# A change to a kernel

A Trainium2 kernel in raw Bass. Each change is traced through the code before it is run; then its result is given, and at the end why.

## The inputs

From the reference program:

~~~python
D_MODEL = 2048
BATCH = 1
SEQ = 256
DEPTH = 2
N_A = DEPTH // 2
N_B = DEPTH - N_A
SSM_WIDTH = D_MODEL
SSM_GROUP = 16
SSM_GROUPS = SSM_WIDTH // SSM_GROUP
SSM_STATE = 64
N_HEADS = 16
N_KV = 4
HPG = N_HEADS // N_KV
HEAD_DIM = D_MODEL // N_HEADS
ATT_WIDTH = N_HEADS * HEAD_DIM
N_BRANCH = 3
CMP_LEN = 32
CMP_STRIDE = 16
SEL_LEN = 64
SEL_TOPK = 16
WINDOW = 512
WIN_QBLOCK = 128
SEL_QCHUNK = 32
SEL_BONUS = 1e3
NEG = -1e30
EPS = 1e-6
DEPTH_2 = 1
GDN_HEADS = 8
GDN_HEAD_DIM = 128
GDN_WIDTH = GDN_HEADS * GDN_HEAD_DIM
GDN_CONV = 4
GDN_CHUNK = 64
MOBA_HEADS = 8
MOBA_HEAD_DIM = 128
MOBA_WIDTH = MOBA_HEADS * MOBA_HEAD_DIM
MOBA_BLOCK = 256
MOBA_TOPK = 3
MOBA_Q_CHUNK = 16
REL_BUCKETS = 32
REL_MAX_DIST = 2048
D_FF = ((8 * D_MODEL // 3 + 255) // 256) * 256
PROJ_SPLITS = (GDN_WIDTH,) * 4 + (GDN_HEADS,) * 2 + (MOBA_WIDTH,) * 3 + (D_MODEL,) * 2
D_PROJ = sum(PROJ_SPLITS)
RMS_EPS = 1e-6
NEG_INF = -1e30
_drawn_inputs = setup_inputs
def setup_inputs(seed=0):
    out = dict(first_inputs(seed))
    for name, value in second_inputs(seed + 1).items():
        if name != "x":
            out[name + "_2"] = value
    return out
def setup_inputs(seed=0):
    import zlib
    import numpy as np
    out = dict(_drawn_inputs(seed))
    spreads = {}
    factors = {'norm_g': 8.0,
     'mod_b': 8.0,
     'ssm_lam_re': 8.0,
     'ssm_b_glu': 8.0,
     'kv_norm_g': 8.0,
     'kv_mod_b': 8.0,
     'cmp_pe': 8.0,
     'cmp_b1': 8.0,
     'cmp_b2': 26.499,
     'q_norm_w_2': 6.084,
     'k_norm_w_2': 5.703}
    for name, (base, spread) in spreads.items():
        noise = np.random.default_rng([zlib.crc32(name.encode()), seed]).standard_normal(out[name].shape)
        drawn = base * np.exp(spread * noise) if base else spread * noise
        out[name] = __import__('jax').numpy.asarray(drawn.astype(out[name].dtype))
    for name, factor in factors.items():
        out[name] = (out[name] * factor).astype(out[name].dtype)
    return out
~~~

## The kernel

This version passes the check below. Parts that the changes do not touch are left out, as marked.

~~~python
import math
from contextlib import ExitStack
import numpy as np
import concourse.bass as bass
import concourse.mybir as mybir
F32 = mybir.dt.float32
ALU = mybir.AluOpType
ACT = mybir.ActivationFunctionType
AX_X = mybir.AxisListType.X
ds = bass.ds
P = 128
T = 256
# ... lines 13 to 20 left out
STILES = G * N // P
SBLOCKS = STILES // 4
# ... lines 23 to 37 left out
COLS = [("final_g", 16), ("mix_g", 16), ("ffn_g", 16), ("conv_w", 96), ("q_norm", 1), ("k_norm", 1), ("o_norm", 1),
        ("c", 16), ("norm_g", 32), ("mod_b", 128), ("kv_norm_g", 16), ("ssm_d", 16), ("b_glu", 16),
# ... lines 40 to 56 left out
MIXED = ("u", "z", "glu", "out", "kv", "q")
# ... lines 58 to 60 left out
ROWS = ("mod0", "z")
# ... lines 62 to 76 left out
TURNS = {n: 4 * k for k, n in enumerate(m for m in MIXED if m not in ROWS)}
def build(nc, t):
    ctx = ExitStack()
    with ctx:
# ... lines 81 to 102 left out
        mod = sb("mod", [P, 128])
# ... lines 104 to 112 left out
        def col(name, lo=0, n=None):
            o, m = COL[name]
            return cols[:, o + lo:o + lo + (m - lo if n is None else n)]
# ... lines 116 to 119 left out
        def A(k, lo=0, n=512):
            return aux[:, 512 * k + lo:512 * k + lo + n]
# ... lines 122 to 125 left out
        SH0, SC0, GT0, KSH, KSC, SH1, SC1, GT1 = (mod[:, 16 * k:16 * k + 16] for k in range(8))
# ... lines 127 to 161 left out
        def stream_mod0(sp):
            for m in range(2):
                n, tile = mod0_slot(m)
                load(sp, n, 0, whole("mod", tile))
            for step in range(STEPS):
                for m in (2 * step + 2, 2 * step + 3):
                    if m < MOD0:
                        n, tile = mod0_slot(m)
                        load(sp, n, 0, whole("mod", tile))
# ... lines 171 to 174 left out
        def sp_u_rest(sp):
# ... lines 176 to 183 left out
            def pair_load(p):
                for x, (n, r) in enumerate(mod_slots("u", p // 2, p % 2)):
                    load(sp, n, r, whole("mod", 2 * PAIRS["u"] + 2 * p + x))
# ... lines 187 to 191 left out
                dense_load(p)
                pair_load(p)
        def stream_mixed(sp, name, src, mod_src):
            with sp.Fori(0, COUNT[name] // 8) as i:
                def rows(p):
                    for x, (n, r) in enumerate(mod_slots(name, i, p)):
                        load(sp, n, r, mod_src(i, 2 * PAIRS[name] + 2 * p + x))
                for p in range(2):
                    for k in (2 * p, 2 * p + 1):
                        n, r = place(name, i, k)
                        load(sp, n, r, src(i, k))
                        if k % 2 == 0:
                            rows(p)
        def tiles_of(name, count=SLOT):
            view = t["t_" + name]
            def src(i, k):
                from_ = view[k:k + 1] if isinstance(i, int) and i == 0 else view[ds(4 * i + k, 1)]
                return (lambda slot: slot[:, 0:count]), from_.rearrange("o p n -> (o p) n")
            return src
        def steps(eng, name, body, count=None):
            count = DENSE[name] if count is None else count
            if count // 4 > 1:
                with eng.Fori(0, count // 4) as i:
                    for k in range(4):
                        body(i, k)
            else:
                for k in range(count - count % 4):
                    body(0, k)
            for k in range(count - count % 4, count):
                body(0, k)
        def place(name, i, k):
            return (BASE[name] + 4 * (k // 2) + 3 * (k % 2), 2 * i) if name in MIXED else (BASE[name] + k, i)
        def mod_slots(name, i, k):
            if name == "u":
                return [(BASE[name] + 2 * k + x, i) for x in range(2)]
            return [(BASE[name] + 4 * k + (2 - x if name == "q" else 1 + x), 2 * i) for x in range(2)]
        def slot_ready(pe, name, i, k):
            n, r = place(name, i, k)
            wait_landed(pe, n, r)
            wait_free(pe, n, r)
            return n % RING
        def dense(pe, name, act, kd=KD, ready=None):
            def body(i, k):
                s = slot_ready(pe, name, i, k)
                w = ring[:, s, :].rearrange("p (j n) -> p j n", n=SLOT_COLS)
                for f in range(2):
                    for j in range(kd):
                        if ready and k == 0 and f == 0 and j % ready[2] == 0:
                            pe.wait_ge(ready[0], ready[1] + j // ready[2] + 1)
                        last = nc.tensor.matmul(bank[s][:, T * f:T * f + T], w[:, j, P * f:P * f + P], act[:, j, :],
                                                start=j == 0, stop=j == kd - 1)
                last.then_inc(products, 1)
            if name not in TURNS:
                steps(pe, name, body)
                return
            pairs = DENSE[name] // 2
            for m in range(DENSE[name]):
                body(m // 4, m % 4)
                if m % 2 == 0 and m:
                    mod_columns(pe, name, (m // 2 - 1) // 2, (m // 2 - 1) % 2)
            mod_columns(pe, name, (pairs - 1) // 2, (pairs - 1) % 2)
        def pe_u_tile(step, o):
            w = ring[:, slice_slot(step) % RING, 0:SLOT // 2].rearrange("p (j n) -> p j n", j=2)
            for j in range(2):
                last = nc.tensor.matmul(bank[o // 2][:, T * (o % 2):T * (o % 2) + T], w[:, j, P * o:P * o + P],
                                        hT[:, 2 * step + j, :], start=step == 0 and j == 0 and o % 2 == 0,
                                        stop=step == STEPS - 1 and j == 1 and o % 2 == 1)
            if step == STEPS - 1 and o % 2:
                last.then_inc(products, 1)
            elif o == 7:
                last.then_inc(slot_free[slice_slot(step) % RING], 1)
        def pe_u_rest(pe):
            for m in range(4):
                pe.wait_ge(u_in[m % 2], 16 * (m // 2 + 1))
                pe.wait_ge(u_drained, m + 1)
                w = U_ROOMS[m % 2].rearrange("p (j n) -> p j n", n=SLOT_COLS)
                for f in range(2):
                    for j in range(KD):
                        last = nc.tensor.matmul(bank[m][:, T * f:T * f + T], w[:, j, P * f:P * f + P], hT[:, j, :],
                                                start=j == 0, stop=j == KD - 1)
# ... lines 272 to 278 stand in the diff
                if m == 3:
                    act.nop().then_inc(slot_free[(BASE["u"] - 1) % RING], 1)
                act.wait_ge(params_in, 16 * N_PARAMS)
                nc.scalar.activation(u_all[:, 2 * m:2 * m + 2, :], bank[m % 4][:].rearrange("p (f n) -> p f n", f=2),
                                     ACT.Copy).then_inc(u_drained, 1)
        def dense_slot(pe, name, i, k, act, ready=None):
            s = slot_ready(pe, name, i, k)
            w = ring[:, s, :].rearrange("p (j n) -> p j n", n=SLOT_COLS)
            for f in range(2):
                for j in range(KD):
                    if ready and f == 0 and j % QUARTER == 0:
                        pe.wait_ge(ready[0], ready[1] + j // QUARTER + 1)
                    last = nc.tensor.matmul(bank[s][:, T * f:T * f + T], w[:, j, P * f:P * f + P], act[:, j, :],
                                            start=j == 0, stop=j == KD - 1)
            last.then_inc(products, 1)
        def dense_piece(s, act, first, count):
            w = ring[:, s, :].rearrange("p (j n) -> p j n", n=SLOT_COLS)
            for m in range(first, first + count):
                f, j = m // KD, m % KD
                last = nc.tensor.matmul(bank[s][:, T * f:T * f + T], w[:, j, P * f:P * f + P], act[:, j, :],
                                        start=j == 0, stop=j == KD - 1)
            if first + count == 2 * KD:
                last.then_inc(products, 1)
        def dense_rows(pe, name, act):
            def body(i, k):
                s = slot_ready(pe, name, i, k)
                w = ring[:, s, :].rearrange("p (j n) -> p j n", n=SLOT_COLS)
                for f in range(TT):
                    for j in range(KD):
                        last = nc.tensor.matmul(bank[s][:, T * f:T * f + T], act[:, j, P * f:P * f + P], w[:, j, :],
                                                start=j == 0, stop=j == KD - 1)
                last.then_inc(products, 1)
            steps(pe, name, body)
# ... lines 312 to 317 stand in the diff
            for n, r in slots:
                wait_landed(dve, n, r)
            s0, s1 = (n % RING for n, _ in slots)
            for j in range(KD):
                at = slice(SLOT_COLS * j, SLOT_COLS * j + SLOT_COLS)
                w, a = ring[:, s0:s1 + 1:s1 - s0, at], acc[:, k % 2]
                if j == 0:
                    nc.vector.tensor_scalar(a, w, c_act[:, j:j + 1], None, ALU.mult)
                else:
                    nc.vector.scalar_tensor_tensor(a, w, c_act[:, j:j + 1], a, ALU.mult, ALU.add)
                if j < KD - 1:
                    dve.drain()
            dve.drain().then_inc(acc_ready, 1)
            for s in (s0, s1):
# ... lines 332 to 338 stand in the diff
                for f in range(2):
                    last = nc.tensor.matmul(column(x, f), ACC[name][:, k % 2, x, P * f:P * f + P], ones[:, 0:1],
                                            start=True, stop=True)
            last.then_inc(acc_used, 1)
        def dve_mods(dve, name):
            with dve.Fori(0, 2) as i:
                for k in range(2):
                    mod_pair(dve, name, i, k)
            dve_mod_bias(dve, name)
# ... lines 348 to 354 stand in the diff
            for a in range(KD // 4):
                for q in range(4):
                    j = 4 * a + q
                    last = nc.tensor.matmul(out[32 * q:32 * q + 32, :], c_act[:, j:j + 1].to_broadcast([P, 32]), w[:, j, :],
                                            start=a == 0, stop=a == KD // 4 - 1)
            last.then_inc(rows_ready_m, 1)
        def mod_row_columns(stage, dst):
            for f in range(2):
                last = nc.tensor.matmul(dst[:, f:f + 1], stage[:, P * f:P * f + P], sel[:], start=True, stop=True)
            last.then_inc(cols_ready, 1)
        def product_ready(act, name, i, k):
            act.wait_ge(products, 4 * i + PBASE[name] + k + 1)
            act.wait_ge(params_in, 16 * N_PARAMS)
            n, r = place(name, i, k)
            return n % RING
        def loop_wait(act, sem, value):
            act.wait_ge(sem, value)
            act.wait_ge(params_in, 16 * N_PARAMS)
        def drain_to(act, name, dst, func=ACT.Copy, scale=1.0):
            def body(i, k):
                s = product_ready(act, name, i, k)
                at = slice(2 * k, 2 * k + 2) if isinstance(i, int) else ds(8 * i + 2 * k, 2)
                nc.scalar.activation(dst[:, at, :], bank[s][:].rearrange("p (f n) -> p f n", f=2), func,
                                     scale=scale).then_inc(slot_free[s], 1)
            steps(act, name, body)
        def wait_drained(eng, name):
            n = BASE[name] + COUNT[name] - 1
            eng.wait_ge(slot_free[n % RING], n // RING + 2)
        SQUARES = {"out": (1, B(1), None), "o": (9, B(0), B(3)), "out2": (17, B(1), None)}
        def act_mean_square(act, sq):
            act.wait_ge(x_ready, 1)
            nc.scalar.activation(sq, xT[:].rearrange("p j n -> p (j n)"), ACT.Square).then_inc(sq_ready, 1)
            act_root(act, 0)
        def act_root(act, k):
            act.wait_ge(ms_ready, k + 1)
            nc.scalar.activation(rstd[:], A(0, 0, T), ACT.Sqrt, scale=1.0 / D, bias=eps[:]).then_inc(std_ready, 1)
        def pe_mean_square(pe, sq):
            pe.wait_ge(sq_ready, 1)
            for j in range(KD):
                last = nc.tensor.matmul(A(0, 0, T), ones[:], sq[:, T * j:T * j + T], start=j == 0, stop=j == KD - 1)
            last.then_inc(ms_ready, 1)
        sq_sum = [W[:, 1024:1536], W[:, 1536:2048]]
        def pool_squares(pool, name):
            first, *rooms = SQUARES[name]
            rooms = [room for room in rooms if room is not None]
            pool.wait_ge(ms_ready, SUMS[name])
            pool.wait_ge(sq_ready, first + 1)
            for n in range(len(rooms)):
                nc.gpsimd.memset(sq_sum[n], 0.0)
            pool.drain()
            def body(i, k):
                pool.wait_ge(sq_ready, 4 * i + first + k + 1)
                for n, room in enumerate(rooms):
                    x = sq_sum[n].rearrange("p (f n) -> p f n", f=2)
                    nc.gpsimd.tensor_tensor(x, x, tiles(room)[:, ds(8 * i + 2 * k, 2), :], ALU.add)
                pool.drain().then_inc(sum_ready, 1)
            steps(pool, name, body, 8)
        SUMS = {"out": 1, "o": 2, "out2": 3}
        sum_ready = sem("sum_ready")
        def pe_residual(pe, name, act, ready):
            dense(pe, name, act, ready=ready)
            pe.wait_ge(sum_ready, 8 * SUMS[name])
            for n in range(1 if SQUARES[name][2] is None else 2):
                for f in range(2):
                    last = nc.tensor.matmul(A(n, 0, T), ones[:], sq_sum[n][:, T * f:T * f + T], start=f == 0, stop=f == 1)
            last.then_inc(ms_ready, 1)
        def act_residual(act, name, dst, k):
            first, sq, sq_gain = SQUARES[name]
            o = COL["final_g"][0]
            def body(i, k):
                s = product_ready(act, name, i, k)
                at = ds(8 * i + 2 * k, 2)
                to, from_ = dst[:, at, :], bank[s][:].rearrange("p (f n) -> p f n", f=2)
                if name == "out":
                    to = to.rearrange("p f (c s) -> p f s c", s=2)
                    from_ = bank[s][:].rearrange("p (f s c) -> p f s c", f=2, s=2)
                nc.scalar.activation(to, from_, ACT.Copy).then_inc(slot_free[s], 1)
                loop_wait(act, x_ready, 4 * i + first + k + 1)
                last = nc.scalar.activation(tiles(sq)[:, at, :], xT[:, at, :], ACT.Square)
                if sq_gain is not None:
# ... lines 435 to 564 left out
        def dve_residual(dve, name, out, gate):
            def body(i, k):
                if name in TURNS and k % 2 == 0:
# ... lines 568 to 581 left out
            if name in TURNS:
# ... lines 583 to 799 left out
        def act_start(act):
            for k in range(RING):
                act.nop().then_inc(slot_free[k], 1)
            act.wait_ge(cols_in, 48)
            nc.scalar.activation(c_act[:], col("c"), ACT.Silu).then_inc(c_ready, 1)
# ... lines 805 to 814 left out
        def pe_mod0(pe):
            pe.nop().then_inc(acc_used, 2)
# ... lines 817 to 852 left out
            pe.wait_ge(bT_kept, SBLOCKS)
# ... lines 854 to 862 left out
        def dve_norm0(dve, step):
# ... lines 864 to 866 left out
            nc.vector.tensor_tensor(SH0[:, at], A(1, first, 2), col("mod_b", first, 2), ALU.add)
            nc.vector.tensor_tensor(SC0[:, at], A(1, 16 + first, 2), col("mod_b", 16 + first, 2), ALU.add)
            dve.drain()
            nc.vector.scalar_tensor_tensor(gain[:, at], SC0[:, at], 1.0, col("norm_g", first, 2), ALU.add, ALU.mult)
# ... lines 871 to 907 left out
        bu_used = sem("bu_used")
# ... lines 909 to 926 left out
        def dve_ssm_params(dve):
            lr, li = col("lam_re"), col("lam_im")
# ... lines 929 to 983 left out
        def dve_ssm_matrices(dve):
# ... lines 985 to 1006 left out
            v.nop().then_inc(bb_ready, 1)
            scaled(CA_RE, CA_IM, C_RE, C_IM, t3, t2, lambda: dve_norm0(dve, 2))
        def pe_transposed(pe, b):
# ... lines 1010 to 1021 left out
            if b == SBLOCKS - 1:
# ... lines 1023 to 1027 left out
            dve.wait_ge(k0_ready, 1)
            nc.vector.tensor_copy(K0, A(2))
            dve.drain()
            nc.vector.tensor_tensor(K0, K0, A(3), ALU.subtract)
            dve.drain()
        def planes(x):
            return x.rearrange("p (k r n) -> p k r n", k=4, r=2)
        def both(x):
            return x.rearrange("p (k o n) -> p k o n", k=4, o=1).to_broadcast([P, 4, 2, P])
        def act_trig(act, b):
            act.wait_ge(frac_ready, b + 1)
            if b > 1:
                act.wait_ge(turned, b - 1)
                act.wait_ge(z_sined, b - 1)
            nc.scalar.activation(NSIN[b % 2], PH, ACT.Sin, scale=-TURN)
            nc.scalar.activation(COS[b % 2], PH, ACT.Sin, scale=TURN / 2)
            act.drain()
            nc.scalar.activation(COS[b % 2], COS[b % 2], ACT.Square)
            act.drain()
            nc.scalar.activation(COS[b % 2], COS[b % 2], ACT.Copy, scale=-2.0, bias=1.0).then_inc(trig_ready, 1)
        def z_place(b):
            m = b // 2
            i, k = m // 4, m % 4
            n, r = place("z", i, k)
            return i, k, n, m, *row_place(m)
        z_rows = bank[1][:]
        def row_place(m):
            return BASE["z"] + 4 * (m % 4 // 2) + 1 + m % 2, 2 * (m // 4)
        def act_ssm(act):
            def finish(b):
                act.wait_ge(ysum_ready, b + 1)
                nc.scalar.activation(u_all[:, b, :], u_all[:, b, :], ACT.Gelu_apprx_tanh).then_inc(y_kept, 1)
            for b in range(SBLOCKS):
                if b + 1 < SBLOCKS:
                    act_trig(act, b + 1)
                if b:
                    finish(b - 1)
                if b % 2:
                    i, k, n, m, row, turn = z_place(b)
                    s = product_ready(act, "z", i, k)
                    nc.scalar.copy(z_all[:, 2 * m:2 * m + 2, :],
                                   bank[s][:].rearrange("p (f n) -> p f n", f=2)).then_inc(slot_free[s], 1)
                    act.wait_ge(rows_ready_m, MOD0 + m + 1)
                    act.wait_ge(cols_ready, MOD0 + m)
                    nc.scalar.copy(rstd[:], z_rows[:, 0:SLOT_COLS]).then_inc(slot_free[row % RING], 1)
            finish(SBLOCKS - 1)
            act.drain()
            nc.scalar.activation(B(1), B(1), ACT.Silu).then_inc(z_kept, 1)
        def pe_ssm(pe):
            def inputs(b):
                pe.wait_ge(bu_used, b + 1)
                for r in range(2):
                    for s in range(2):
                        for k in range(4):
                            rows = slice(32 * k, 32 * k + 32)
                            at = P * (2 * s + r)
                            last = nc.tensor.matmul(A(k, P * r, P), BT[rows, b, at:at + P], u_all[rows, b, P * s:P * s + P],
                                                    start=s == 0, stop=s == 1)
                last.then_inc(bu_ready, 1)
            def outputs(b):
                pe.wait_ge(turned, b + 1)
                pe.wait_ge(z_sined, b + 1)
                if b:
                    pe.wait_ge(ysum_ready, b)
                y = bank[2][:, 0:T]
                zc, zs = planes(ZC), planes(ZS)
                for k in range(4):
                    rows = slice(32 * k, 32 * k + 32)
                    nc.tensor.matmul(y[rows, 0:P], K0[rows, 32 * b:32 * b + 32], u_all[rows, b, 0:P], start=True, stop=False)
                for m, (c, z, r) in enumerate(((CA_RE, zc, 0), (CA_RE, zs, 1), (CA_IM, zs, 0), (CA_IM, zc, 1))):
                    for k in range(4):
                        rows, at = slice(32 * k, 32 * k + 32), 32 * (4 * b + k)
                        nc.tensor.matmul(y[rows, 1:P], c[:, at:at + 32], z[:, k, r, 0:P - 1], start=False, stop=m == 3)
                for m, (c, z, r) in enumerate(((C_RE, zc, 0), (C_RE, zs, 1), (C_IM, zs, 0), (C_IM, zc, 1))):
                    for k in range(4):
                        rows, at = slice(32 * k, 32 * k + 32), 32 * (4 * b + k)
                        last = nc.tensor.matmul(y[rows, P:2 * P], c[:, at:at + 32], z[:, k, r, :], start=m == 0, stop=m == 3)
                last.then_inc(y_ready, 1)
            pe.wait_ge(u_drained, 8)
            inputs(0)
# ... lines 1108 to 1114 stand in the diff
                    slot_ready(pe, "z", i, k)
                dense_piece(n % RING, hT, KD * (b % 2), KD)
                if b % 2 == 0:
                    if m:
                        old, old_turn = row_place(m - 1)
                        wait_free(pe, old + RING, old_turn)
                        mod_row_columns(rstd[:], z_rows[:, 256 + 2 * m - 2:256 + 2 * m])
# ... lines 1122 to 1127 stand in the diff
        def dve_turns(dve, b):
            dve.wait_ge(turns_ready, b + 1)
            nc.vector.tensor_scalar(ROUNDED, PH, ROUND, ROUND, ALU.add, ALU.subtract).then_inc(rounded, 1)
        def dve_ssm(dve):
            v = nc.vector
            def finish(b):
                dve.wait_ge(y_ready, b + 1)
                v.scalar_tensor_tensor(u_all[:, b, :], u_all[:, b, :], col("ssm_d", b, 1), bank[2][:, 0:T],
                                       ALU.mult, ALU.add).then_inc(ysum_ready, 1)
            v.nop().then_inc(bu_used, 1)
            dve_turns(dve, 1)
            for b in range(SBLOCKS):
                z, ms, zc = planes(Z[b % 2]), planes(MS), planes(ZC)
                w = aux[:].rearrange("p (k x n) -> p k x n", k=4, x=4)[:, :, 0:2, :]
                co, si = COS[b % 2], NSIN[b % 2]
                dve.wait_ge(trig_ready, b + 1)
                dve.wait_ge(bu_ready, b + 1)
                dve.wait_ge(frac_ready, min(b + 2, SBLOCKS))
                v.tensor_tensor(ms, w, both(si), ALU.mult)
                if b > 1:
                    dve.wait_ge(z_sined, b - 1)
                v.tensor_tensor(z, w, both(co), ALU.mult).then_inc(bu_used, 1)
                dve.drain()
                v.tensor_tensor(z[:, :, 0, :], z[:, :, 0, :], ms[:, :, 1, :], ALU.subtract)
                v.tensor_tensor(z[:, :, 1, :], z[:, :, 1, :], ms[:, :, 0, :], ALU.add)
                dve.drain()
                for k in range(4):
                    m = mag2[:, 4 * b + k:4 * b + k + 1].to_broadcast([P, P])
                    for r in range(2):
                        v.tensor_tensor_scan(z[:, k, r, :], m, z[:, k, r, :], 0.0, ALU.mult, ALU.add)
                if b + 2 < SBLOCKS:
                    dve_turns(dve, b + 2)
                dve.drain()
                if b:
                    finish(b - 1)
                co3 = co.rearrange("p (k n) -> p k n", k=4)
                v.tensor_tensor(zc[:, :, 0, :], z[:, :, 0, :], co3, ALU.mult)
                v.scalar_tensor_tensor(zc[:, :, 1, :], z[:, :, 1, :], -1.0, co3, ALU.mult, ALU.mult)
                dve.drain().then_inc(turned, 1)
            finish(SBLOCKS - 1)
        def dve_z_bias(dve):
            dve.wait_ge(cols_ready, MOD0 + 8)
            at = 4 * PAIRS["z"]
            nc.vector.tensor_tensor(mod[:, at:at + 16], z_rows[:, 256:272], col("mod_b", at, 16), ALU.add)
            dve.drain()
        def pool_ssm(pool):
            g = nc.gpsimd
            def turns_of(b):
                if b:
                    pool.wait_ge(trig_ready, b)
                f = turns[:, 4 * b:4 * b + 4].rearrange("p (a o) -> p a o", o=1).to_broadcast([P, 4, P])
                even = cst("iota").rearrange("p (o c s) -> p o s c", o=1, s=2)[:, :, 0, :].to_broadcast([P, 4, P])
                g.tensor_tensor(PH.rearrange("p (k n) -> p k n", k=4), f, even, ALU.mult)
                pool.drain().then_inc(turns_ready, 1)
                pool.wait_ge(rounded, b + 1)
                g.tensor_tensor(PH, PH, ROUNDED, ALU.subtract).then_inc(frac_ready, 1)
            pool.wait_ge(angle_ready, 1)
            pool.wait_ge(x_in, 32)
            pool.wait_ge(h_ready, 4)
            for b in range(2):
                turns_of(b)
            for b in range(SBLOCKS):
                if b + 2 < SBLOCKS:
                    turns_of(b + 2)
                pool.wait_ge(turned, b + 1)
                if b:
                    pool.wait_ge(y_ready, b)
                g.tensor_tensor(planes(ZS), planes(Z[b % 2]), both(NSIN[b % 2]), ALU.mult)
                pool.drain().then_inc(z_sined, 1)
        def act_glu(act):
            s_all = tiles(B(2))
            def body(i, k):
                s = product_ready(act, "glu", i, k)
                for f in range(2):
                    at = 2 * k + f
                    o = COL["b_glu"][0] + at
                    last = nc.scalar.activation(s_all[:, ds(8 * i + at, 1), :].rearrange("p a n -> p (a n)"),
                                                bank[s][:, T * f:T * f + T], ACT.Sigmoid,
                                                bias=cols[:, ds(8 * i + o, 1)])
                last.then_inc(slot_free[s], 1)
            steps(act, "glu", body)
        def dve_glu(dve):
            for s in range(DENSE["glu"]):
                if s % 2 == 0:
                    mod_pair(dve, "glu", s // 4, s // 2 % 2)
                if s == 0:
                    dve_z_bias(dve)
                    dve.wait_ge(yz_ready, 1)
                n, r = place("glu", s // 4, s % 4)
                dve.wait_ge(slot_free[n % RING], r + n // RING + 2)
                nc.vector.tensor_tensor(B(2, 512 * s, 512), B(2, 512 * s, 512), B(1, 512 * s, 512),
                                        ALU.mult).then_inc(glu_ready, 1)
            dve_mod_bias(dve, "glu")
        def pool_glu(pool):
            pool.wait_ge(y_kept, SBLOCKS)
# ... lines 1223 to 1260 left out
        def dve_norm1(dve):
            dve_rstd(dve, 1)
            dve_modulated(dve, tiles(B(0)), col("kv_norm_g"), KSC, KSH)
            dve_mods(dve, "kv")
            dve_modulated(dve, hT[:], col("norm_g", 16, 16), SC1, SH1)
# ... lines 1266 to 1272 left out
        def dve_cmp_in(dve):
            wait_drained(dve, "kv")
            for k, src in ((0, KC), (1, VC)):
                for h in range(2):
                    pe_ = col("pe", 32 * k + 16 * h, 16)
# ... lines 1278 to 1296 left out
        def act_cmp(act):
            for k in range(2):
                s = product_ready(act, "cmp", 0, k)
                nc.scalar.activation(hid[:, k, :], bank[s][:, 0:60], ACT.Gelu_apprx_tanh,
                                     bias=col("cmp_b1", k, 1)).then_inc(hid_act, 1)
                act.wait_ge(hid_act, k + 1)
                act.nop().then_inc(slot_free[s], 1)
            act.wait_ge(cmp_out, 1)
            nc.scalar.activation(kcT, A(1, 0, 60), ACT.Identity, bias=col("cmp_b2", 0, 1)).then_inc(kc_kept, 1)
# ... lines 1306 to 1486 left out
        def dve_attend(dve):
# ... lines 1488 to 1490 left out
            v.nop().then_inc(o_used, 1)
# ... lines 1492 to 1616 left out
        def dve_final0(dve):
# ... lines 1618 to 1634 left out
            dve_modulated(dve, xT[:], col("final_g"), None, None, signal=False)
# ... lines 1636 to 1686 left out
        def dve_conv(dve, it):
# ... lines 1688 to 1691 left out
            cw = col("conv_w").rearrange("p (j k) -> p j k", k=4)
# ... lines 1693 to 1977 left out
        def dve_scan(dve):
            v = nc.vector
            v.nop().then_inc(oh_kept, 1)
# ... lines 1981 to 2052 left out
        def dve_norms(dve):
            v = nc.vector
            v.tensor_scalar(q_scaled, col("q_norm"), SCALE, None, ALU.mult)
# ... lines 2056 to 2062 left out
            for s in range(2):
# ... lines 2064 to 2070 left out
                v.scalar_tensor_tensor(r, r, (q_scaled, col("k_norm"))[s], aux[:], ALU.mult, ALU.mult).then_inc(norm_used, 1)
# ... lines 2072 to 2075 left out
            v.scalar_tensor_tensor(x, x, col("o_norm"), aux[:], ALU.mult, ALU.mult).then_inc(norm_used, 1)
# ... lines 2077 to 2446 left out
        def _(sp):
            sp_start(sp)
            mod_tiles = tiles_of("mod")
# ... lines 2450 to 2454 left out
            sp.wait_ge(y_kept, SBLOCKS)
# ... lines 2456 to 2485 left out
        def _(pe):
# ... lines 2487 to 2490 left out
            pe.wait_ge(y_kept, SBLOCKS)
# ... lines 2492 to 2554 left out
            pe.wait_ge(o_used, MB0 + len(MB) + 1)
            pe_mix(pe)
            pe.wait_ge(mix_ready, 1)
            pe_late_residual(pe, "out2", tiles(B(0)), o_halves, OUT2_H)
            pe_ffn(pe)
        @block.scalar
        def _(act):
            act_start(act)
            act_ssm_params(act)
            act_mean_square(act, B(2))
            act_mod0(act)
            act_u(act, 0)
            act_trig(act, 0)
            act_u(act, 4)
            act_ssm(act)
            act_glu(act)
            act_residual(act, "out", tiles(B(3)), 1)
            act_kv(act)
            act_cmp(act)
            drain_to(act, "q", q_all, ACT.Copy, SCALE)
            act_gates_raw(act)
            act_zc(act)
            act_attend(act)
            act_late_residual(act, "o", tiles(B(2)), 2)
            act_final0(act)
            for s in range(LCOUNT["gdn"]):
                act_raw(act, s)
                if s == AHEAD - 1:
                    act_beta_raw(act)
                if s == AHEAD:
                    act_beta(act)
                    act_conv(act, 0)
                if s == 3:
                    act_beta_cum(act)
                    act_beta_wide(act, 0)
                if s == 4:
                    act_beta_wide(act, 1)
                    act_beta_exps(act)
                    act_conv(act, 1)
                    act_decay(act)
                if s == 5:
                    act_qk_roots(act, 0)
                    act_qk_roots(act, 1)
                if s == 6:
                    act_conv(act, 2)
                if s == 7:
                    act_qk_roots(act, 2)
                    act_conv(act, 3)
                if s == 8:
                    act_qk_roots(act, 3)
            act_conv(act, 4)
            act_conv(act, 5)
            for s in range(LCOUNT["za"]):
                late_drain(act, "za", s, two_tiles(za, s), ACT.Silu)
            act_qkb(act)
            act_scan(act)
            act_norms(act)
            for s in range(1, LCOUNT["gb"]):
                late_keep(act, "gb", s)
                late_act(act, "gb", s - 1, two_tiles(gb_all, s - 1), ACT.Sigmoid)
            late_act(act, "gb", 3, two_tiles(gb_all, 3), ACT.Sigmoid)
            act_moba(act)
            act_mix(act)
            act_late_residual(act, "out2", tiles(B(2)), 3)
            act_ffn(act)
        @block.gpsimd
        def _(pool):
            pool_ssm(pool)
            pool_glu(pool)
            pool_squares(pool, "out")
            pool_attend(pool)
            pool_squares(pool, "o")
            pool_squares(pool, "out2")
        @block.vector
        def _(dve):
            dve_start(dve)
            dve_ssm_params(dve)
            dve.wait_ge(c_ready, 1)
            dve_ssm_matrices(dve)
            for step in range(3, STEPS):
                dve_norm0(dve, step)
            nc.vector.nop().then_inc(h_ready, 4)
            dve_k0(dve)
            dve_turns(dve, 0)
            dve_mods(dve, "u")
            dve_ssm(dve)
            dve_glu(dve)
            dve.wait_ge(x_again, 32)
            dve_residual(dve, "out", tiles(B(3)), GT0)
            dve_norm1(dve)
            dve_cmp_in(dve)
            dve_cmp(dve)
            dve_mods(dve, "q")
            dve_zc(dve)
            dve_attend(dve)
            nc.vector.tensor_tensor(gain[:], col("final_g"), col("mix_g"), ALU.mult)
            dve_late_residual(dve, "o", tiles(B(1)), o_halves, tiles(B(2)), GT1, gain)
            dve_final0(dve)
            dve_fold_beta(dve)
            dve_conv(dve, 0)
            dve_beta(dve)
            dve_conv(dve, 1)
            dve_beta_sums(dve)
            dve_decay(dve)
            dve_conv(dve, 2)
            dve_qk(dve, 0)
            dve_qk(dve, 1)
            dve_conv(dve, 3)
            dve_qk(dve, 2)
            dve_qk(dve, 3)
            dve_heads(dve)
            dve_conv(dve, 4)
            dve_conv(dve, 5)
            dve_solve(dve)
            dve_scan(dve)
            dve_norms(dve)
            dve_qkb(dve)
            dve_moba(dve)
            dve_mix(dve)
            dve_late_residual(dve, "out2", tiles(B(0)), o_halves, tiles(B(2)), None, col("ffn_g"))
            dve_ffn(dve)
def constants():
    i = np.arange(P)
    con = {
        "ident": np.eye(P),
        "causal": np.concatenate([np.zeros((P, P)), np.where(i[None, :] <= i[:, None], 0, NEG)], 1),
        "cum": (i[:, None] // CH == i[None, :] // CH) & (i[:, None] <= i[None, :]),
        "same": i[:, None] // CH == i[None, :] // CH,
        "decay_neg": np.where((i[:, None] // CH == i[None, :] // CH) & (i[:, None] <= i[None, :]), 0, NEG),
        "strict": i[:, None] % CH < np.arange(CH)[None, :],
    }
    tok = np.arange(TT)[None, :, None] * P + i[:, None, None]
    seen = (np.arange(NCMP) * CMP_STRIDE + CMP_LEN - 1)[None, None, :] <= tok
    con["cmp_neg"] = np.where(seen, 0, NEG).reshape(P, -1)
    con["cmp_one"] = seen.reshape(P, -1)
    flips = np.concatenate([con["ident"][::-1], con["causal"][::-1, P:]], 1).astype(np.float32)
    con["iota"] = np.broadcast_to(np.arange(T), (P, T))
    con = np.concatenate([np.asarray(con[n], np.float32) for n, _ in CONSTS], 1)
    eye = np.zeros((P, 16, CH), np.float32)
    for p in range(P):
        for c in range(16):
            eye[p, c, 16 * (p % 4) + c] = 1
    dist = np.maximum(T - 1 - np.arange(512), 0)
    d = dist.astype(np.float32)
    ratio = np.log(np.maximum(d, np.float32(16)) / np.float32(16)) / np.float32(math.log(2048 / 16))
    large = np.minimum(16 + (ratio * np.float32(16)).astype(np.int32), 31)
    bucket = np.where(dist < 16, dist, large)
    onehot = (np.arange(32)[:, None] == bucket[None, :]).astype(np.float32)
    return np.ascontiguousarray(con), eye, onehot, flips
def ring_tiles(x, w_qg, w_in, kv):
    def cut(w):
        return w.reshape(-1, P, w.shape[1] // SLOT_COLS, SLOT_COLS).transpose(2, 1, 0, 3).reshape(w.shape[1] // SLOT_COLS, P, -1)
    def part(w, first, name):
        return cut(w[:, first:first + SLOT_COLS * (COUNT | LCOUNT)[name]])
    z_first = D + 48
    zs = cut(w_qg[:, z_first + D:z_first + 3 * D])
    return {
        "mod": cut(np.concatenate([x["mod_w"][0], x["kv_mod_w"], x["mod_w"][1]], 1)),
        "uk": x["ssm_w_in"][0][:, 0:D // 2].reshape(STEPS, 2, P, D // 2).transpose(0, 2, 1, 3).reshape(STEPS, P, -1),
        "u": cut(x["ssm_w_in"][0][:, D // 2:D]), "z": cut(x["ssm_w_in"][0][:, D:2 * D]),
        "glu": cut(x["ssm_w_glu"][0]), "out": cut(x["ssm_w_out"][0]),
        "kv": cut(kv[:, 0:D]), "kvrow": part(kv, D, "kvrow"),
        "cmp": x["cmp_w1"].reshape(2, CMP_LEN, P, P).transpose(0, 2, 1, 3).reshape(2, P, -1),
        "q": cut(w_qg[:, 0:D]), "zc": part(w_qg, z_first, "zc"),
        "zs": zs.reshape(2, 4, 2, P, SLOT).swapaxes(0, 1).reshape(16, P, SLOT),
        "o": cut(x["nsa_w_o"][0]), "gdn": part(w_in, 0, "gdn"), "za": part(w_in, 3072, "za"),
# ... lines 2721 to 2726 left out
def lay_out(x):
# ... lines 2728 to 2732 left out
    packed = {
        "c": feat(x["c"]), "norm_g": feat(x["norm_g"]),
        "mod_b": feat(np.concatenate([x["mod_b"][0], x["kv_mod_b"], x["mod_b"][1]])),
# ... lines 2736 to 2773 left out
def kernel(**inputs):
# ... lines 2775 to 2777 left out
    arrays = lay_out(inputs)
# ... lines 2779 to 2782 left out
~~~

## The check

Each version is built for the chip and then run in the instruction-level simulator with its race detector on. The run must end, and the outputs must be finite and agree with the reference within bounds. A version can fail by a data race, a semaphore race, a deadlock, NaN or inf, wrong values, a read of memory that it has not written, or a refusal by the build. The simulator fills memory that was never written with NaN and refuses most reads of bytes that still belong to an earlier tile.

## Change 1, to the kernel above

~~~diff
--- before.py
+++ after.py
@@ -272,7 +272,6 @@
                 last.then_inc(products, 1)
                 if m:
                     mod_columns(pe, "u", (m - 1) // 2, (m - 1) % 2)
-            mod_columns(pe, "u", 1, 1)
         def act_u(act, first):
             for m in range(first, first + 4):
                 act.wait_ge(products, m + 1)
@@ -312,6 +311,7 @@
         ACC = {n: (B(1, 0, 1024) if n == "q" else E[:, 0:1024] if n == "u" else E[:, 1024:2048])
                .rearrange("p (b x n) -> p b x n", b=2, x=2) for n in TURNS}
         MOD_BANK = {n: 2 + k % 2 for k, n in enumerate(TURNS)}
+        MOD_AT = {n: T if n == "u" else 0 for n in TURNS}
         def mod_pair(dve, name, i, k):
             slots, acc = mod_slots(name, i, k), ACC[name]
             dve.wait_ge(acc_used, 2 * i + TURNS[name] + k + 1)
@@ -332,7 +332,7 @@
                 nc.vector.nop().then_inc(slot_free[s], 1)
         def mod_columns(pe, name, i, k):
             def column(x, f):
-                at = 512 * MOD_BANK[name] + 4 * k + 2 * x + f
+                at = 512 * MOD_BANK[name] + MOD_AT[name] + 4 * k + 2 * x + f
                 return aux[:, slice(8 * i + at, 8 * i + at + 1) if isinstance(i, int) else ds(8 * i + at, 1)]
             pe.wait_ge(acc_ready, 2 * i + TURNS[name] + k + 1)
             for x in range(2):
@@ -348,7 +348,7 @@
         def dve_mod_bias(dve, name):
             dve.wait_ge(acc_used, TURNS[name] + 6)
             at = 4 * PAIRS[name]
-            nc.vector.tensor_tensor(mod[:, at:at + 16], A(MOD_BANK[name], 0, 16), col("mod_b", at, 16), ALU.add)
+            nc.vector.tensor_tensor(mod[:, at:at + 16], A(MOD_BANK[name], MOD_AT[name], 16), col("mod_b", at, 16), ALU.add)
             dve.drain()
         def mod_rows(n, out):
             w = ring[:, n % RING, :].rearrange("p (j n) -> p j n", n=SLOT_COLS)
@@ -1108,7 +1108,7 @@
             for b in range(SBLOCKS):
                 if b:
                     outputs(b - 1)
-                if b + 1 < SBLOCKS:
+                if b and b + 1 < SBLOCKS:
                     inputs(b + 1)
                 i, k, n, m, row, turn = z_place(b)
                 if b % 2 == 0:
@@ -1122,6 +1122,9 @@
                     wait_landed(pe, row, turn)
                     wait_free(pe, row, turn)
                     mod_rows(row, z_rows[:, 0:SLOT_COLS])
+                if b == 0:
+                    mod_columns(pe, "u", 1, 1)
+                    inputs(1)
             outputs(SBLOCKS - 1)
             wait_free(pe, row + RING, turn)
             mod_row_columns(rstd[:], z_rows[:, 256 + 14:256 + 16])
~~~

### Trace

1. Hunks in order.
 - `pe_u_rest` loses its last `mod_columns(pe, "u", 1, 1)`. It touches `acc_ready`, `acc_used` and aux bank 2.
 - A new dict `MOD_AT` gives 256 for "u" and 0 for the others.
 - `column` in `mod_columns` adds `MOD_AT[name]`.
 - `dve_mod_bias` reads `A(MOD_BANK[name], MOD_AT[name], 16)`.
 - In `pe_ssm`, the in-loop `inputs(b + 1)` is skipped at b = 0.
 - After `mod_rows` at b = 0, `mod_columns(pe, "u", 1, 1)` and `inputs(1)` are added.

2. Columns. "u" is first in `MIXED` and is not in `ROWS`, so TURNS["u"] = 0 and MOD_BANK["u"] = 2. The largest write for i = 1, k = 1 is 1024 + 256 + 8 + 4 + 2 + 1 = 1295, which is column 271 of bank 2. The bias read covers columns 256 to 271. `inputs` writes `A(k, P * r, P)`, columns 0 to 255 of each bank. The bytes are disjoint, the reader matches the writers, and `A(2, 256, 16)` stays inside one bank.

3. Does the `start=True` of a column matmul spoil an open `inputs` group in bank 2? In `inputs`, s = 0 starts and s = 1 stops for each r, and all of them are issued before the column matmuls. The Trainium skill (PSUM page) says that the start flag clears only the has_written bits of the bank, not the data. The groups are finished by then, so nothing is lost.

4. Could the earlier columns collide with `dve_k0`, which reads `A(2)`? The vector queue runs `dve_k0` with its copy and drain before `dve_mods(dve, "u")`. Each `mod_columns` waits on `acc_ready`, raised by `dve.drain().then_inc(acc_ready, 1)` in `mod_pair`. The columns therefore come after that read.

5. Count `acc_used` for "u". `pe_mod0` gives 2 through `pe.nop().then_inc(acc_used, 2)`. `pe_u_rest` runs m = 0..3 and calls `mod_columns` at m = 1, 2, 3, for (0,0), (0,1), (1,0). That leaves 2 + 3 = 5.
 - `mod_pair` waits on `2 * i + TURNS[name] + k + 1`: 1, 2, 3, 4. All four are reached with 5, so all four accumulators are built and `acc_ready` reaches 4.
 - `dve_mods` then calls `dve_mod_bias`, which does `dve.wait_ge(acc_used, TURNS[name] + 6)`, a wait for 6. The sixth unit must come from `mod_columns(pe, "u", 1, 1)`.

6. Where does the tensor queue issue that call now? `pe_ssm` does `pe.wait_ge(u_drained, 8)`, then `inputs(0)`, then the loop. The moved call stands at the end of loop trip b = 0, so it is behind `inputs(0)`.
 - `inputs(0)` opens with `pe.wait_ge(bu_used, b + 1)`, a wait for 1.
 - The first `bu_used` increment printed is `v.nop().then_inc(bu_used, 1)` at the head of `dve_ssm`.
 - The vector block runs `dve_turns(dve, 0)`, `dve_mods(dve, "u")`, `dve_ssm(dve)`. The nop is behind the bias wait of step 5.

7. Could another engine supply either unit? For `bu_used`, the other printed increment is the `z` product inside the `dve_ssm` loop, also later on the vector queue. The counts fit exactly: the nop gives 1 for `inputs(0)`, and the product at b = 0 gives 2 for `inputs(1)`. A hidden extra unit would let `inputs(1)` overwrite aux before that product read it. For `acc_used`, the next name's first `mod_pair` waits for 5, its TURNS being 4, the double-buffer count that 2 plus one unit per call gives. An extra unit does not fit there either. Lines 909 to 926 are left out, but these counts leave no room.

8. Does the sequencer nop escape the wait? `dve.wait_ge(acc_used, 6)` precedes it on the same vector queue, and waits there hold later instructions. The scalar queue does not help: `u_drained` can reach 8, but that raises neither semaphore.

9. Remaining places. `inputs(1)` after the moved call would wait for `bu_used` 2, which the `z` product at b = 0 gives once `bu_ready` is 1; at b = 1 the loop then issues `inputs(2)`. No input block is skipped or repeated. Bank 2 reads by the bias would be ordered by `acc_used`, and `inputs(1)` by `bu_used`. None of this is reached.

10. Weighing: the tensor queue stands in `inputs(0)` with `bu_used` at 0, and the vector queue stands in `dve_mod_bias` with `acc_used` at 5. Each one's release lies behind the other's wait, on every schedule. No earlier race or bad value was found in the new column placement. The forecast is a deadlock.

Verdict before the run: it deadlocks (chance of passing: 3 in 100).

### Result

The version deadlocked.

~~~text
DeadlockException: Deadlock detected!
simulate(): machine quiescent with 45 timeline(s) still parked — deadlock:
  core 0 I-11203: parked on SemWait { wait: SyncWait { sync_type: semaphore, id: 153, ant_name: Some("frac_ready"), wait_mode: sem_ge_imm, wait_value: Some(2), wait_reg: None }, receive_overhead_ns: 8 }
  core 0 I-12916: parked on SemWait { wait: SyncWait { sync_type: semaphore, id: 160, ant_name: Some("rounded"), wait_mode: sem_ge_imm, wait_value: Some(2), wait_reg: None }, receive_overhead_ns: 35 }
  core 0 I-13731: parked on SemWait { wait: SyncWait { sync_type: semaphore, id: 114, ant_name: Some("acc_used"), wait_mode: sem_ge_imm, wait_value: Some(6), wait_reg: None }, receive_overhead_ns: 7 }
  core 0 I-17921: parked on SemWait { wait: SyncWait { sync_type: semaphore, id: 109, ant_name: Some("slot_free0"), wait_mode: sem_ge_reg, wait_value: None, wait_reg: Some("SP_tmp_178") }, receive_overhead_ns: 0 }
  core 0 I-1806: parked on SemWait { wait: SyncWait { sync_type: semaphore, id: 156, ant_name: Some("bu_used"), wait_mode: sem_ge_imm, wait_value: Some(1), wait_reg: None }, receive_overhead_ns: 29 }
[cut]
~~~

## Trying a fix

Steps 5 and 6 found it: the message's `bu_used` wait for 1 is the tensor queue in `inputs(0)`, its `acc_used` wait for 6 the vector queue in `dve_mod_bias`. The `bu_used` unit must come before that bias wait.

~~~diff
--- before.py
+++ after.py
@@ -1138,5 +1138,4 @@
                 v.scalar_tensor_tensor(u_all[:, b, :], u_all[:, b, :], col("ssm_d", b, 1), bank[2][:, 0:T],
                                        ALU.mult, ALU.add).then_inc(ysum_ready, 1)
-            v.nop().then_inc(bu_used, 1)
             dve_turns(dve, 1)
             for b in range(SBLOCKS):
@@ -2640,4 +2639,5 @@
             dve_k0(dve)
             dve_turns(dve, 0)
+            dve.drain().then_inc(bu_used, 1)
             dve_mods(dve, "u")
             dve_ssm(dve)
~~~

`inputs(0)` can now run during `dve_mods`, so the moved `mod_columns` raises `acc_used` to 6 and frees the bias. The drains in `dve_k0` finish its reads of `A(2)` and `A(3)` first; the bias columns are disjoint from the input columns. The total of `bu_used` is unchanged, and `inputs(1)` still waits for 2. The remaining risk is a left-out reader of aux, or a slot wait at b = 0, that relied on the later unit. Chance of passing: 88 in 100.

The patched version passed the check.

The run confirms that the cycle is gone and that the moved calls and columns 256 to 271 pass in the simulator; the patched version was not run on a chip. The patch cures the fault and keeps the whole change. `inputs(0)` still waits for `dve_turns(dve, 0)`, as it did before the change, but no longer for all of `dve_mods(dve, "u")`.

## Why change 1 failed

The rule is in the code: a wait holds what follows it on its queue, so two queues stop for good when each one's release stands behind the other's wait.

In the kernel before the change, `mod_columns(pe, "u", 1, 1)` stood in `pe_u_rest`, ahead of `inputs(0)`, so the bias wait was met first. A chip would hang too, since the same counts cannot be met there (not run).

The trace in hindsight. The forecast was right. Steps 5 to 7 decided it, and they hold. Recounted: 2 + 3 = 5; the largest column is 1024 + 256 + 15 = 1295, column 271 of bank 2; the bias reads columns 256 to 271.

Step 7 argued over left-out lines that no hidden increment exists; the parked waits settle that doubt. The patched version keeps the column placement of steps 2 and 3, so its pass supports them in the simulator. The trace named no second fault.

To carry over. When a semaphore-raising call is moved later on one engine's queue, list every wait it now stands behind, and check that none depends, directly or through other queues, on an instruction queued after a wait that the call itself feeds.
